# A change to a kernel

A Trainium2 kernel in Tile for eight cores. Each change is traced through the code before it is run; then its result is given, and at the end why.

## The inputs

From the reference program:

~~~python
D_MODEL = 1024
BATCH = 1
SEQ = 512
DEPTH = 2
HEAD_DIM = 64
BLOCK = 128
A_HEADS = 8
A_PATTERNS = ((128, 1), (512, 4), (2048, 16))
A_WIDTH = A_HEADS * HEAD_DIM
B_HEADS = 4
B_QK_DIM = HEAD_DIM
B_V_DIM = 2 * HEAD_DIM
B_WIDTH = B_HEADS * B_V_DIM
C_HEADS = 8
C_Q_RANK = 768
C_KV_RANK = 256
C_NOPE = 64
C_ROPE = 32
C_V = 64
C_WIDTH = C_HEADS * C_V
ROPE_THETA = 10000.0
REL_BUCKETS = 32
REL_MAX_DIST = 2048
IN_SIZES = (A_WIDTH, A_WIDTH, A_WIDTH,
            2 * B_HEADS * B_QK_DIM, 2 * B_HEADS * B_QK_DIM, B_WIDTH,
            C_Q_RANK, C_KV_RANK, C_ROPE)
D_IN = 3 * A_WIDTH + 4 * B_HEADS * B_QK_DIM + B_WIDTH + C_Q_RANK + C_KV_RANK + C_ROPE
N_BRANCH = 3
FFN_HIDDEN = -(-8 * D_MODEL // (3 * 256)) * 256
EPS = 1e-6
NEG = -1e30
kernel_name = 'hybrid_gated_dilated_diff_mla_block'
_drawn_inputs = setup_float32
def setup_float32(seed: int = 0) -> dict:
    key = jax.random.key(0)
    ks = jax.random.split(key, 24)
    f32 = jnp.float32
    def nrm(k, shape, scale):
        return jax.random.normal(k, shape, f32) * scale
    def gain(k, shape):
        return 1.0 + 0.05 * jax.random.normal(k, shape, f32)
    return {
        'x': nrm(ks[0], (BATCH, SEQ, D_MODEL), 1.0),
        'rel_bias_table': nrm(ks[1], (REL_BUCKETS, A_HEADS + B_HEADS), 0.5),
        'ln_mix_g': gain(ks[2], (DEPTH, D_MODEL)),
        'w_in': nrm(ks[3], (DEPTH, D_MODEL, D_IN), D_MODEL ** -0.5),
        'lambda_q1': nrm(ks[4], (DEPTH, B_QK_DIM), 0.1),
        'lambda_k1': nrm(ks[5], (DEPTH, B_QK_DIM), 0.1),
        'lambda_q2': nrm(ks[6], (DEPTH, B_QK_DIM), 0.1),
        'lambda_k2': nrm(ks[7], (DEPTH, B_QK_DIM), 0.1),
        'diff_subln_g': gain(ks[8], (DEPTH, B_V_DIM)),
        'mla_q_norm_g': gain(ks[9], (DEPTH, C_Q_RANK)),
        'w_uq': nrm(ks[10], (DEPTH, C_Q_RANK, C_HEADS * (C_NOPE + C_ROPE)), C_Q_RANK ** -0.5),
        'mla_kv_norm_g': gain(ks[11], (DEPTH, C_KV_RANK)),
        'w_ukv': nrm(ks[12], (DEPTH, C_KV_RANK, C_HEADS * (C_NOPE + C_V)), C_KV_RANK ** -0.5),
        'w_gate': nrm(ks[13], (DEPTH, D_MODEL, N_BRANCH * D_MODEL), D_MODEL ** -0.5),
        'b_gate': nrm(ks[14], (DEPTH, N_BRANCH * D_MODEL), 0.1),
        'w_br_a': nrm(ks[15], (DEPTH, A_WIDTH, D_MODEL), A_WIDTH ** -0.5),
        'w_br_b': nrm(ks[16], (DEPTH, B_WIDTH, D_MODEL), B_WIDTH ** -0.5),
        'w_br_c': nrm(ks[17], (DEPTH, C_WIDTH, D_MODEL), C_WIDTH ** -0.5),
        'w_o': nrm(ks[18], (DEPTH, D_MODEL, D_MODEL), D_MODEL ** -0.5),
        'ln_ffn_g': gain(ks[19], (DEPTH, D_MODEL)),
        'w_ffn_gate': nrm(ks[20], (DEPTH, D_MODEL, FFN_HIDDEN), D_MODEL ** -0.5),
        'w_ffn_up': nrm(ks[21], (DEPTH, D_MODEL, FFN_HIDDEN), D_MODEL ** -0.5),
        'w_ffn_down': nrm(ks[22], (DEPTH, FFN_HIDDEN, D_MODEL), FFN_HIDDEN ** -0.5),
        'final_norm_g': gain(ks[23], (D_MODEL,)),
    }
def setup_float32(seed=0):
    import zlib
    import numpy as np
    out = dict(_drawn_inputs(seed))
    spreads = {}
    factors = {'mla_q_norm_g': 8.0, 'mla_kv_norm_g': 5.442}
    for name, (base, spread) in spreads.items():
        noise = np.random.default_rng([zlib.crc32(name.encode()), seed]).standard_normal(out[name].shape)
        drawn = base * np.exp(spread * noise) if base else spread * noise
        out[name] = __import__('jax').numpy.asarray(drawn.astype(out[name].dtype))
    for name, factor in factors.items():
        out[name] = (out[name] * factor).astype(out[name].dtype)
    return out
def setup_inputs():
    return {k: jnp.asarray(v).astype(jnp.bfloat16) for k, v in setup_float32(0).items()}
~~~

## The kernel

This version passes the check below. Parts that the changes do not touch are left out, as marked.

~~~python
import math
import numpy as np
from concourse import bass, mybir
AX8 = ("core_a", "core_b", "hbm")
F32 = mybir.dt.float32
F32R = mybir.dt.float32r
F16 = mybir.dt.float16
BF = mybir.dt.bfloat16
ALU = mybir.AluOpType
ACT = mybir.ActivationFunctionType
AXL = mybir.AxisListType
NEG = -1e30
def input_shard_spec():
    s3 = (None, None, AX8)
    return {
        "x": s3, "w_o": s3, "w_br_a": s3, "w_br_b": s3, "w_br_c": s3,
        "w_ffn_gate": s3, "w_ffn_up": s3, "w_uq": s3, "w_ukv": s3,
        "w_ffn_down": (None, AX8, None),
        "ln_mix_g": (None, AX8), "ln_ffn_g": (None, AX8),
        "mla_q_norm_g": (None, AX8), "mla_kv_norm_g": (None, AX8),
        "final_norm_g": (AX8,),
    }
def _bucket(d):
    d = np.maximum(d, 0)
    lr = (np.log(np.maximum(d, 1).astype(np.float32) / np.float32(16)) / np.float32(math.log(2048 / 16))).astype(np.float32)
    large = np.minimum(16 + (lr * np.float32(16)).astype(np.int32), 31)
    return np.where(d < 16, d, large)
def _consts():
    e = np.arange(640)
    d = 511 - e
    b = _bucket(d)
    oh = np.zeros((34, 640), np.float32)
    oh[b, e] = 8.0
    c = ((d >= 0) & (d <= 128)).astype(np.float64) + ((d >= 0) & (d % 4 == 0)) + ((d >= 0) & (d % 16 == 0))
    oh[32] = np.where(c > 0, 8.0 * np.log(np.maximum(c, 1.0)), NEG)
    oh[33] = np.where(d >= 0, 0.0, NEG)
    pos = np.arange(512, dtype=np.float32)
    inv = np.float32(10000.0) ** (-np.arange(0, 32, 2, dtype=np.float32) / np.float32(32))
    ang = (pos[:, None] * inv[None, :]).astype(np.float32)
    cos, sin = np.cos(ang), np.sin(ang)
    cs = np.concatenate([cos, cos], 1).reshape(4, 128, 32).transpose(1, 0, 2).reshape(128, 128)
    sn = np.concatenate([-sin, sin], 1).reshape(4, 128, 32).transpose(1, 0, 2).reshape(128, 128)
    p = np.arange(128)
    mask = np.where(p[:, None] >= p[None, :], 0.0, NEG)
    pack = np.concatenate([np.eye(128), cs, sn, mask, np.eye(128)[::-1]], 1).astype(np.float32)
    return oh, pack
def kernel(tc, ins, outs):
    nc = tc.nc
    ins = {k: v[(slice(None),) * len(v.shape)] for k, v in ins.items()}
    pid = nc.partition_id()
    oh_np, pack_np = _consts()
    oh_d = nc.inline_tensor(oh_np, name="oh_c")
    pack_d = nc.inline_tensor(pack_np, name="pack_c")
    g_dram = nc.dram_tensor("g_bias", [2, 640], F32)
    from contextlib import ExitStack
    with ExitStack() as es:
        wp = es.enter_context(tc.sbuf_pool(name="wp", bufs=1))
        cp = es.enter_context(tc.sbuf_pool(name="cp", bufs=1))
        tp = es.enter_context(tc.sbuf_pool(name="tp", bufs=2))
        pm = es.enter_context(tc.psum_pool(name="pm", bufs=3))
        pa = es.enter_context(tc.psum_pool(name="pa", bufs=2))
        p1 = es.enter_context(tc.psum_pool(name="p1", bufs=1))
        def mm(name):
            return pm.tile([128, 512], F32, name=name, tag="mm")
        def sm_(name):
            return p1.tile([128, 512], F32, name=name, tag="sm")
        xt = cp.tile([128, 4, 128], BF, name="xt")
        nc.sync.dma_start(out=xt[:], in_=ins["x"][0].rearrange("(a p) f -> p a f", p=128))
        pack = cp.tile([128, 640], F32, name="pack")
        nc.scalar.dma_start(out=pack[:], in_=pack_d[:, :])
        gb = cp.tile([128, 16], BF, name="gb")
        nc.vector.memset(gb[:], 0.0)
        nc.scalar.dma_start(out=gb[:, 0:2], in_=ins["ln_mix_g"].rearrange("l p -> p l"))
        nc.scalar.dma_start(out=gb[0:96, 2:4], in_=ins["mla_q_norm_g"].rearrange("l p -> p l"))
        nc.scalar.dma_start(out=gb[96:128, 2:4], in_=ins["mla_kv_norm_g"].rearrange("l p -> p l"))
        tabs = cp.tile([32, 2], BF, name="tabs")
        tab = ins["rel_bias_table"]
        oh = cp.tile([34, 640], F32, name="oh")
        lt = cp.tile([1, 4, 2, 64], BF, name="lt")
# ... lines 80 to 82 left out
        def load_small():
            nc.sync.dma_start(out=gb[:, 4:6], in_=ins["ln_ffn_g"].rearrange("l p -> p l"))
            nc.sync.dma_start(out=gb[:, 6:7], in_=ins["final_norm_g"].rearrange("(p o) -> p o", o=1))
            nc.sync.dma_start(out=gb[:, 7:9], in_=ins["diff_subln_g"].rearrange("l p -> p l"))
            for br in range(3):
                nc.sync.dma_start(out=gb[:, 9 + 2 * br:11 + 2 * br],
                                  in_=ins["b_gate"][:, bass.ds(pid * 128 + 1024 * br, 128)].rearrange("l p -> p l"))
            for j, n in enumerate(("lambda_q1", "lambda_k1", "lambda_q2", "lambda_k2")):
                nc.sync.dma_start(out=lt[:, j], in_=ins[n].unsqueeze(0))
        def kp(ap):
            return ap.rearrange("(k p) c -> p k c", p=128)
        W = []
        for l in range(2):
            w = {}
            for n, sh in (("c", [128, 8, 128]), ("q", [128, 8, 128]), ("k", [128, 8, 128]), ("v", [128, 8, 256]),
                          ("g", [128, 3, 8, 128]), ("u", [128, 8, 256]), ("ac", [128, 8, 128]), ("b", [128, 4, 128]),
                          ("o", [128, 8, 128]), ("fg", [128, 8, 384]), ("fu", [128, 8, 384]), ("fd", [128, 3, 1024])):
                w[n] = W[0][n] if l and n[0] == "f" else wp.tile(sh, BF, name=f"w{n}{l}")
            W.append(w)
        def dep(dma, gate):
            if gate is not None:
                tc.add_manual_dep(dma.ins, gate.ins.name,
                                  mybir.DependencyInfo(mybir.DependencyClass.Sync, mybir.DependencyReason.DATA), reason="throttle")
        def load(l, names, gate=None):
            w = W[l]
            wi = ins["w_in"][l]
            def ld(out, in_):
                dep(nc.sync.dma_start(out=out, in_=in_), gate)
            for n in names:
                if n == "c":
                    ld(w["c"][:, :, 0:96], kp(wi[:, bass.ds(pid * 96 + 3072, 96)]))
                    ld(w["c"][:, :, 96:128], kp(wi[:, bass.ds(pid * 32 + 3840, 32)]))
                elif n == "q":
                    ld(w["q"][:, :, 0:64], kp(wi[:, bass.ds(pid * 64, 64)]))
                    ld(w["q"][:, :, 64:128], kp(wi[:, bass.ds(pid * 64 + 1536, 64)]))
                elif n == "k":
                    ld(w["k"][:, :, 0:64], kp(wi[:, bass.ds(pid * 64 + 512, 64)]))
                    ld(w["k"][:, :, 64:128], kp(wi[:, bass.ds(pid * 64 + 2048, 64)]))
                elif n == "v":
                    ld(w["v"][:, :, 0:128], kp(wi[:, bass.ds((pid // 2) * 128 + 2560, 128)]))
                    ld(w["v"][:, :, 128:192], kp(wi[:, bass.ds(pid * 64 + 1024, 64)]))
                    ld(w["v"][:, :, 192:224], kp(wi[:, 4096:4128]))
                    nc.vector.tensor_copy(out=w["v"][:, :, 224:240], in_=w["v"][:, :, 208:224])
                    nc.vector.tensor_copy(out=w["v"][:, :, 240:256], in_=w["v"][:, :, 192:208])
                elif n == "u":
                    ld(w["u"][0:96, :, 0:96], ins["w_uq"][l].rearrange("(k p) c -> p k c", p=96))
                    ld(w["u"][96:128, :, 128:256], ins["w_ukv"][l].rearrange("(k p) c -> p k c", p=32))
                    nc.vector.tensor_copy(out=w["u"][0:96, :, 96:112], in_=w["u"][0:96, :, 80:96])
                    nc.vector.tensor_copy(out=w["u"][0:96, :, 112:128], in_=w["u"][0:96, :, 64:80])
                elif n == "g":
                    for br in range(3):
                        ld(w["g"][:, br], kp(ins["w_gate"][l][:, bass.ds(pid * 128 + 1024 * br, 128)]))
                elif n == "ac":
                    ld(w["ac"][0:64], ins["w_br_a"][l].rearrange("(k p) c -> p k c", p=64))
                    ld(w["ac"][64:128], ins["w_br_c"][l].rearrange("(k p) c -> p k c", p=64))
                elif n == "b":
                    ld(w["b"][:], kp(ins["w_br_b"][l]))
                elif n == "o":
                    ld(w["o"][:], kp(ins["w_o"][l]))
                elif n == "fg":
                    ld(w["fg"][:, :, 0:352], kp(ins["w_ffn_gate"][l]))
                elif n == "fu":
                    ld(w["fu"][:, :, 0:352], kp(ins["w_ffn_up"][l]))
                elif n == "fd":
                    ld(w["fd"][:, 0:2], ins["w_ffn_down"][l][0:256].rearrange("(k p) c -> p k c", p=128))
                    ld(w["fd"][0:96, 2], ins["w_ffn_down"][l][256:352])
        load(0, ["c"])
        warm = cp.tile([128, 1], F32, name="warm")
# ... lines 151 to 155 left out
        idbf = cp.tile([128, 128], BF, name="idbf")
        nc.vector.tensor_copy(out=idbf[:], in_=id32)
        id16 = cp.tile([128, 128], F16, name="id16")
        nc.vector.tensor_copy(out=id16[:], in_=id32)
        ones16 = cp.tile([128, 128], F16, name="ones16")
        nc.vector.memset(ones16[:], 1.0)
        onesbf = cp.tile([128, 2], BF, name="onesbf")
        nc.vector.memset(onesbf[:], 1.0)
        sel = cp.tile([128, 2], BF, name="sel")
# ... lines 165 to 167 left out
        mh = cp.tile([128, 8], F32, name="mh")
        nc.vector.memset(mh[:], -0.5)
        inv_n = cp.tile([128, 2, 2], F32, name="inv_n")
        nc.vector.memset(inv_n[:, :, 0:1], 1.0 / 768)
        nc.vector.memset(inv_n[:, :, 1:2], 1.0 / 256)
        gv = cp.tile([128, 16], F32, name="gv")
        nc.vector.tensor_copy(out=gv[:, 0:4], in_=gb[:, 0:4])
        H = range(2)
        def pair(name, sh, dt):
            return [cp.tile(sh, dt, name=f"{name}{h}") for h in H]
        X = pair("X", [128, 256], F32)
        xg_all = pair("xg_all", [128, 8, 256], F16)
        st_all = pair("st_all", [128, 8, 2], F32)
        cq_all = pair("cq_all", [128, 8, 256], F16)
        cst_all = pair("cst_all", [128, 8, 4], F32)
        ob_all = pair("ob_all", [128, 8, 32], F16)
        yb_all = pair("yb_all", [128, 8, 4, 32], F16)
        yac_all = pair("yac_all", [128, 8, 256], F16)
        mg_all = pair("mg_all", [128, 8, 256], F16)
        xf_all = pair("xf_all", [128, 8, 256], F16)
        sf_all = pair("sf_all", [128, 8, 2], F32)
        pt_all = cq_all
        h2 = pair("h2", [128, 8, 256], F16)
        part = h2
        so_all = pair("so_all", [128, 8, 2], F32)
        xo_all = xg_all
        tab_ab = cp.tile([128, 2, 512], F32, name="tab_ab")
        tab_c = cp.tile([128, 512], F32, name="tab_c")
        TB = {"A": tab_ab[:, 0], "B": tab_ab[:, 1], "C": tab_c[:]}
        nlam = cp.tile([128, 2], F32, name="nlam")
        shared = [t[:] for g in (xg_all, st_all, cq_all, cst_all, ob_all, yb_all, yac_all, mg_all, xf_all, sf_all, so_all) for t in g]
        cc = es.enter_context(tc.collective(replica_groups=[list(range(8))], shared_outs=shared, sems=48))
        semi = iter(cc.sems)
        def gather(dst, src, pat="R p f -> S p R f"):
            s = next(semi)
            cc.remote_dma_broadcast_einops(dst, src, remote_sem=s, repeat=pat)
            cc.wait_inc(s, 16, acquire=[dst])
        def a2a(dst, src, pat):
            s = next(semi)
            cc.remote_dma_broadcast_einops(dst, src, remote_sem=s, rearrange=pat)
            cc.wait_inc(s, 16, acquire=[dst])
        gate = {}
        KV = []
        for l in range(2):
            kA = cp.tile([128, 512], F16, name=f"kA{l}")
            kB = cp.tile([128, 512], F16, name=f"kB{l}")
            V = cp.tile([128, 4, 320], F16, name=f"V{l}")
            Q = cp.tile([128, 512], F16, name=f"Q{l}")
            kcat = cp.tile([128, 4, 96], F32, name=f"kcat{l}")
            KV.append((Q, kA, kB, V, kcat))
        def zeros(l):
            Q, kA, kB, V, kcat = KV[l]
            e = nc.vector if l else nc.gpsimd
            e.memset(W[l]["u"][:], 0.0)
            e.memset(kA[64:128, :], 0.0)
            e.memset(kB[0:64, :], 0.0)
            e.memset(V[:, :, 192:256], 0.0)
        zeros(0)
        for h in H:
            px = mm("px")
            for a in range(2):
                nc.tensor.matmul(px[:, 128 * a:128 * a + 128], xt[:, 2 * h + a], idbf[:], start=True, stop=True)
            nc.vector.tensor_copy(out=X[h][:], in_=px[:, 0:256])
        def ffn_pads():
            if True:
                nc.vector.memset(W[0]["fg"][:, :, 352:384], 0.0)
                nc.vector.memset(W[0]["fu"][:, :, 352:384], 0.0)
                nc.vector.memset(W[0]["fd"][96:128, 2, :], 0.0)
        gate = {}
        tabr = []
        def prep_bias1():
            tabsel = cp.tile([34, 2], F32, name="tabsel")
            sel34 = cp.tile([34, 2], F32, name="sel34")
            nc.vector.tensor_copy(out=tabsel[0:32, :], in_=tabs[:])
            nc.vector.tensor_copy(out=tabsel[32:34, :], in_=pack[0:2, 0:2])
            gsb = cp.tile([2, 640], F32, name="gsb")
            for a, b in ((0, 512), (512, 640)):
                gp = mm("gps")
                nc.tensor.matmul(gp[0:2, 0:b - a], tabsel[:], oh[:, a:b], start=True, stop=True)
                nc.vector.tensor_copy(out=gsb[:, a:b], in_=gp[0:2, 0:b - a])
            nc.sync.dma_start(out=g_dram[:, :], in_=gsb[:])
            base = g_dram[:, :]
            src = bass.AP(base.tensor, 0, [[1, 128], [640, 2], [1, 512]])
            for j in range(2):
                tr = tp.tile([128, 512], F32, name="tr", tag="L")
                nc.sync.dma_start(out=tr[:], in_=src[:, j])
                tabr.append(tr)
        def prep_bias2():
            i0 = nc.vector.tensor_copy(out=gv[:, 4:16], in_=gb[:, 4:16])
            dep(i0, gate["kv", 0, 0])
            for l in range(2):
                li = 0.8 - 0.6 * math.exp(-0.3 * l)
                nc.vector.tensor_scalar(gv[:, 7 + l:8 + l], gv[:, 7 + l:8 + l], 1.0 - li, None, op0=ALU.mult)
            nc.vector.tensor_scalar(gv[:, 9:15], gv[:, 9:15], 0.5, None, op0=ALU.mult)
            for j in range(2):
                tr = tabr[j]
                fl = mm("flip")
                nc.tensor.matmul(fl[:], pack[:, 512:640], tr[:], start=True, stop=True)
                nc.vector.tensor_copy(out=tab_ab[:, j], in_=fl[:])
            nc.vector.memset(tab_c[:, 0:384], 0.0)
            nc.vector.tensor_copy(out=tab_c[:, 384:512], in_=pack[:, 384:512])
            lp = cp.tile([1, 2, 2, 64], F32, name="lp")
            for j in range(2):
                i1 = nc.vector.tensor_tensor(out=lp[:, j], in0=lt[:, 2 * j], in1=lt[:, 2 * j + 1], op=ALU.mult)
                dep(i1, gate["kv", 0, 0])
            ls = cp.tile([1, 2, 2], F32, name="ls")
            nc.vector.tensor_reduce(out=ls[:], in_=lp[:], axis=AXL.X, op=ALU.add)
            le = cp.tile([1, 2, 2], F32, name="le")
            nc.scalar.activation(le[:], ls[:], ACT.Exp)
            ln = cp.tile([1, 2], F32, name="ln")
            nc.vector.tensor_tensor(out=ln[:], in0=le[:, 1], in1=le[:, 0], op=ALU.subtract)
            for l in range(2):
                li = 0.8 - 0.6 * math.exp(-0.3 * l)
                nc.vector.tensor_scalar(ln[:, l:l + 1], ln[:, l:l + 1], -li, None, op0=ALU.add)
            one1 = cp.tile([1, 128], F32, name="one1")
            nc.vector.memset(one1[:], 1.0)
            lps = mm("lps")
            nc.tensor.matmul(lps[:, 0:2], one1[:], ln[:], start=True, stop=True)
            nc.vector.tensor_copy(out=nlam[:], in_=lps[:, 0:2])
        def rsqrt(x, n, name):
            r = tp.tile([128, n], F32, name=name, tag=name)
            nc.gpsimd.tensor_tensor(out=r[:], in0=x, in1=mh[:, 0:n], op=ALU.pow)
            return r
        def send_x(h, gcol, dst, st_dst):
            xg = tp.tile([128, 256], F16, name="xg", tag="xg")
            g = nc.vector.tensor_scalar(xg[:], X[h][:], gv[:, gcol:gcol + 1], None, op0=ALU.mult)
            gather(dst[h][:], xg[:])
            send_stats(h, st_dst)
            return g
        def send_stats(h, st_dst):
            sq = tp.tile([128, 256], BF, name="sq", tag="sq")
            nc.scalar.activation(sq[:], X[h][:], ACT.Square)
            ps = sm_("ssq")
            for a in range(2):
                nc.tensor.matmul(ps[:, a:a + 1], sq[:, 128 * a:128 * a + 128], onesbf[:, 0:1], start=True, stop=True)
            st = tp.tile([128, 2], F32, name="st", tag="st")
            nc.vector.tensor_copy(out=st[:], in_=ps[:, 0:2])
            gather(st_dst[h][:], st[:])
        def rstd_tok(st_all_h, name, hx):
            s = tp.tile([128, 2], F32, name=name + "s", tag=name + "s" + hx)
            nc.vector.tensor_reduce(out=s[:], in_=st_all_h[:].rearrange("p r a -> p a r"), axis=AXL.X, op=ALU.add)
            ms = tp.tile([128, 2], F32, name=name + "m", tag=name + "m" + hx)
            nc.vector.tensor_scalar(ms[:], s[:], 1.0 / 1024, 1e-6, op0=ALU.mult, op1=ALU.add)
            r = rsqrt(ms[:], 2, name + "r" + hx)
            return ms, r
        def rstd_bcast(r, name, dt, hx):
            ps = sm_("rb_ps")
            for a in range(2):
                dg = tp.tile([128, 128], F16, name="dg", tag="dg")
                nc.vector.tensor_scalar(dg[:], id16[:], r[:, a:a + 1], None, op0=ALU.mult)
                nc.tensor.matmul(ps[:, 128 * a:128 * a + 128], ones16[:], dg[:], start=True, stop=True)
            rb = tp.tile([128, 256], dt, name=name, tag=name + hx)
            nc.scalar.copy(rb[:], ps[:, 0:256])
            return rb
        def attn(i, q_ap, k_ap, tb, scale, v_fn, o_evac):
            n = 128 * (i + 1)
            S = pa.tile([128, 512], F32, name="S", tag="s")
            nc.tensor.matmul(S[:, 0:n], q_ap, k_ap(n), start=True, stop=True)
            L = tp.tile([128, 512], F32, name="L", tag="L")
            nm = tp.tile([128, 1], F32, name="nm", tag="nm")
            nc.vector.tensor_tensor_reduce(out=L[:, 0:n], in0=S[:, 0:n], in1=tb[:, 512 - n:512], scale=-scale,
                                           scalar=3e38, op0=ALU.add, op1=ALU.min, accum_out=nm[:])
            P = tp.tile([128, 512], F16, name="P", tag="P")
            sm = tp.tile([128, 1], F32, name="sm", tag="sm")
            nc.scalar.activation(P[:, 0:n], L[:, 0:n], ACT.Exp, bias=nm[:], scale=-1.0, accum_out=sm[:])
            rs = tp.tile([128, 1], F32, name="rs", tag="rs")
            nc.vector.reciprocal(rs[:], sm[:])
            dg = tp.tile([128, 128], F16, name="dga", tag="dga")
            nc.vector.tensor_scalar(dg[:], id16[:], rs[:], None, op0=ALU.mult)
            PT = p1.tile([128, 512], F32, name="PT", tag="pt")
            for kb in range(i + 1):
                nc.tensor.matmul(PT[:, 128 * kb:128 * kb + 128], P[:, 128 * kb:128 * kb + 128], dg[:], start=True, stop=True)
            pt = tp.tile([128, 512], F16, name="pts", tag="pts")
            nc.scalar.copy(pt[:, 0:n], PT[:, 0:n])
            O = p1.tile([128, 512], F32, name="O", tag="o")
            for kb in range(i + 1):
                nc.tensor.matmul(O[:, 0:128], v_fn(kb), pt[:, 128 * kb:128 * kb + 128], start=(kb == 0), stop=(kb == i))
            o_evac(O)
        st8 = [dict(), dict()]
        def C(l, h):
            w = W[l]
            pc = mm("pc")
            for R in range(8):
                nc.tensor.matmul(pc[:, 0:256], w["c"][:, R], xg_all[h][:, R], start=(R == 0), stop=(R == 7))
            cg = tp.tile([128, 256], F16, name="cg", tag="cg")
            gate["c", l, h] = nc.scalar.activation(cg[:], pc[:, 0:256], ACT.Copy, scale=gv[:, 2 + l:3 + l])
            gather(cq_all[h][:], cg[:])
            sq = tp.tile([128, 256], BF, name="sqc", tag="sqc")
            nc.scalar.activation(sq[:], pc[:, 0:256], ACT.Square)
            ps = sm_("cssq")
            for a in range(2):
                nc.tensor.matmul(ps[:, 2 * a:2 * a + 2], sq[:, 128 * a:128 * a + 128], sel[:], start=True, stop=True)
            st = tp.tile([128, 4], F32, name="cst", tag="cst")
            nc.vector.tensor_copy(out=st[:], in_=ps[:, 0:4])
            gather(cst_all[h][:], st[:])
        def N(l, h):
            st8[h]["msx"], st8[h]["rx"] = rstd_tok(st_all[h], "rx", str(h))
            st8[h]["rbx"] = rstd_bcast(st8[h]["rx"], "rbx", F32, str(h))
        def QK(l, h):
# ... lines 367 to 379 left out
        def VV(l, h):
# ... lines 381 to 383 left out
            kr = tp.tile([128, 2, 64], F32, name="kr", tag="kr")
# ... lines 385 to 393 left out
        def rope(out, x, xs, h):
            t1 = tp.tile([128, 2, 32], F32, name="t1", tag="t1")
            t2 = tp.tile([128, 2, 32], F32, name="t2", tag="t2")
            nc.vector.tensor_tensor(out=t1[:], in0=x, in1=rcs[:, 2 * h:2 * h + 2], op=ALU.mult)
            nc.vector.tensor_tensor(out=t2[:], in0=xs, in1=rsn[:, 2 * h:2 * h + 2], op=ALU.mult)
            return nc.vector.tensor_tensor(out=out, in0=t1[:], in1=t2[:], op=ALU.add)
        def B(l, h):
            Q, kA, kB, V, kcat = KV[l]
            oB = tp.tile([128, 256], F16, name="oB", tag="oB")
            def ev(O, a):
                gate["b", l, h] = nc.scalar.copy(oB[:, 128 * a:128 * a + 128], O[:, 0:128])
            for a in range(2):
                i = 2 * h + a
                attn(i, Q[:, 128 * i:128 * i + 128], lambda n: kB[:, 0:n], TB["B"], 0.125,
                     lambda kb: V[:, kb, 0:128], lambda O, a=a: ev(O, a))
            a2a(ob_all[h][:], oB[:], "R p (S f) -> S p R f")
        def A(l, h):
            Q, kA, kB, V, kcat = KV[l]
            yac = st8[h]["yac"] = tp.tile([128, 256], F16, name="yac", tag="yac")
            for a in range(2):
                i = 2 * h + a
                attn(i, Q[:, 128 * i:128 * i + 128], lambda n: kA[:, 0:n], TB["A"], 0.125,
                     lambda kb: V[:, kb, 128:256],
                     lambda O, a=a: nc.scalar.copy(yac[0:64, 128 * a:128 * a + 128], O[0:64, 0:128]))
        def BC(l, h):
            ob = tp.tile([128, 4, 32], F32, name="ob", tag="ob")
# ... lines 420 to 422 left out
            sq = tp.tile([128, 128], BF, name="sqb", tag="sqb")
# ... lines 424 to 426 left out
            ms = tp.tile([128, 1], F32, name="msb", tag="msb")
            nc.vector.tensor_scalar(ms[:], ps[:, 0:1], 1.0 / 128, 1e-6, op0=ALU.mult, op1=ALU.add)
            r = rsqrt(ms[:], 1, "rb1")
            dg = tp.tile([128, 128], F16, name="dgb", tag="dgb")
# ... lines 431 to 433 left out
            yb = tp.tile([128, 128], F16, name="yb", tag="yb")
# ... lines 435 to 438 left out
        def G(l, h):
            w = W[l]
            for br in range(3):
                pg = mm("pg")
                for R in range(8):
                    nc.tensor.matmul(pg[:, 0:256], w["g"][:, br, R], xg_all[h][:, R], start=(R == 0), stop=(R == 7))
                z = tp.tile([128, 256], F32, name="z", tag="z")
                nc.vector.tensor_tensor(out=z[:], in0=pg[:, 0:256], in1=st8[h]["rbx"][:], op=ALU.mult)
                t = tp.tile([128, 256], F16, name=f"tg{br}", tag=f"tg{br}")
                nc.scalar.activation(t[:], z[:], ACT.Tanh, bias=gv[:, 9 + 2 * br + l:10 + 2 * br + l], scale=0.5)
                st8[h]["tg", br] = t
        def U(l, h):
# ... lines 451 to 453 left out
            s = tp.tile([128, 2, 2], F32, name="cs_s", tag="cs_s")
# ... lines 455 to 457 left out
            ms = tp.tile([128, 2, 2], F32, name="cs_m", tag="cs_m")
# ... lines 459 to 462 left out
            qc = tp.tile([128, 2, 128], F32, name="qc", tag="qc")
# ... lines 464 to 481 left out
        def CA(l, h):
            Q, kA, kB, V, kcat = KV[l]
            qCT, kCT = KC[l]
            yac = st8[h]["yac"]
            for a in range(2):
                i = 2 * h + a
                attn(i, qCT[:, 128 * i:128 * i + 128], lambda n: kCT[:, 0:n], TB["C"], 96.0 ** -0.5,
                     lambda kb: V[:, kb, 192:320],
                     lambda O, a=a: nc.scalar.copy(yac[64:128, 128 * a:128 * a + 128], O[64:128, 0:128]))
            gather(yac_all[h][:], yac[:])
        def BR(l, h):
            w = W[l]
            tg = [st8[h]["tg", br] for br in range(3)]
            mt = tp.tile([128, 256], F32, name="mt", tag="mt")
            m2 = tp.tile([128, 256], F32, name="m2", tag="m2")
            m3 = tp.tile([128, 256], F32, name="m3", tag="z")
            mg = tp.tile([128, 256], F16, name="mg", tag="mg")
# ... lines 499 to 511 left out
        def O_(l, h):
            w = W[l]
            po = mm("po")
            for R in range(8):
                nc.tensor.matmul(po[:, 0:256], w["o"][:, R], mg_all[h][:, R], start=(R == 0), stop=(R == 7))
            nc.vector.scalar_tensor_tensor(out=X[h][:], in0=po[:, 0:256], scalar=0.5, in1=X[h][:], op0=ALU.mult, op1=ALU.add)
            gate["xf", l, h] = send_x(h, 4 + l, xf_all, sf_all)
        def FN(l, h):
            _, rf = rstd_tok(sf_all[h], "rf", str(h))
            rb = rstd_bcast(rf, "rbf", F16, str(h))
            for c in range(2):
                nc.vector.tensor_tensor(out=h2[h][:, 4 * c:4 * c + 4], in0=xf_all[h][:, 4 * c:4 * c + 4],
                                        in1=rb[:].unsqueeze(1).to_broadcast([128, 4, 256]), op=ALU.mult)
        def FG(l, h):
            w = W[l]
            hid = st8[h]["hid"] = tp.tile([128, 3, 256], F16, name="hid", tag="hid")
            for m in range(3):
# ... lines 529 to 531 left out
                t = tp.tile([128, 256], F16, name="ft", tag="ft")
                nc.scalar.activation(t[:], pg[:, 0:256], ACT.Tanh, scale=0.5)
                sg = tp.tile([128, 256], F32, name="sg", tag="sg")
# ... lines 535 to 539 left out
        def FD(l, h):
            w = W[l]
            hid = st8[h]["hid"]
            for s2 in range(4):
# ... lines 544 to 551 left out
                else:
                    nc.vector.tensor_scalar(o, pd[:], 0.5, None, op0=ALU.mult)
            a2a(pt_all[h][:], part[h][:], "R p S f -> S p R f")
        def R_(l, h):
            pr = mm("pr")
            for R in range(8):
                nc.tensor.matmul(pr[:, 0:256], id16[:], pt_all[h][:, R], start=(R == 0), stop=(R == 7))
            nc.vector.tensor_tensor(out=X[h][:], in0=pr[:, 0:256], in1=X[h][:], op=ALU.add)
            if l == 0:
                gate["xg", 1, h] = send_x(h, 1, xg_all, st_all)
        def F1(h):
            xg = tp.tile([128, 256], F16, name="xg", tag="xg")
            nc.vector.tensor_scalar(xg[:], X[h][:], gv[:, 6:7], None, op0=ALU.mult)
            pf = mm("pf")
            for a in range(2):
                nc.tensor.matmul(pf[:, 128 * a:128 * a + 128], xg[:, 128 * a:128 * a + 128], id16[:], start=True, stop=True)
            fx = tp.tile([128, 256], F16, name="fx", tag="fx")
            nc.vector.tensor_copy(out=fx[:], in_=pf[:, 0:256])
            gather(xo_all[h][:], fx[:])
            send_stats(h, so_all)
        def F2(h):
            _, r = rstd_tok(so_all[h], "ro", str(h))
            xv = xo_all[h][:].rearrange("p r (a f) -> p a r f", a=2)
            for a in range(2):
                ot = tp.tile([128, 8, 128], BF, name="ot", tag="L")
                nc.vector.tensor_scalar(ot[:], xv[:, a], r[:, a:a + 1], None, op0=ALU.mult)
                (nc.sync if a else nc.scalar).dma_start(out=outs[0][0, 256 * h + 128 * a:256 * h + 128 * a + 128, :],
                                                        in_=ot[:].rearrange("p r f -> p (r f)"))
        KC = []
        for l in range(2):
            KC.append((cp.tile([96, 512], F32R, name="qCT", tag="qCT"), cp.tile([96, 512], F32R, name="kCT", tag="kCT")))
        es.enter_context(tc.manual_schedule(engines={mybir.EngineType.Pool, mybir.EngineType.SP}))
        load(0, ["q", "k"])
        g0 = send_x(0, 0, xg_all, st_all)
        prep_bias1()
        load(0, ["v"])
        load_small()
        g1 = send_x(1, 0, xg_all, st_all)
        C(0, 0)
        N(0, 0)
# ... lines 592 to 597 left out
        ffn_pads()
        load(0, ["g"], gate["c", 0, 1])
        for l in range(2):
            if l:
# ... lines 602 to 636 left out
            if l == 0:
                load(1, ["k", "v"], gate["xf", 0, 1])
            FD(l, 0)
            FN(l, 1)
            if l == 0:
                load(1, ["u", "g"], gate["pt", 0, 0])
            R_(l, 0)
            FG(l, 1)
            if l:
                F1(0)
            else:
                load(1, ["ac", "b", "o"], gate["xg", 1, 0])
                C(1, 0)
                N(1, 0)
                QK(1, 0)
                VV(1, 0)
            FD(l, 1)
            R_(l, 1)
        F2(0)
        F1(1)
        F2(1)
~~~

## The check

Each version is built for the chip and then run in the instruction-level simulator with its race detector on. The run must end, and the outputs must be finite and agree with the reference within bounds. A version can fail by a data race, a semaphore race, a deadlock, NaN or inf, wrong values, a read of memory that it has not written, or a refusal by the build. The simulator fills memory that was never written with NaN and refuses most reads of bytes that still belong to an earlier tile. Tile gives a tile its slot at its first write; tiles of one tag take their slots in the order in which the code first writes them, while other ready work may be reordered; a deadlock over slots is found when the kernel is built.

## Change 1, to the kernel above

~~~diff
--- before.py
+++ after.py
@@ -44,6 +44,230 @@
     mask = np.where(p[:, None] >= p[None, :], 0.0, NEG)
     pack = np.concatenate([np.eye(128), cs, sn, mask, np.eye(128)[::-1]], 1).astype(np.float32)
     return oh, pack
+class _Tile:
+    def __init__(self, plan, tag, bufs, fixed, psum):
+        self.plan, self.tag, self.bufs, self.fixed, self.psum = plan, tag, bufs, fixed, psum
+        self.buf = 0 if fixed else None
+        self.acc = []
+    def __getitem__(self, key):
+        return _View(self, (("__getitem__", (key,)),))
+class _View:
+    def __init__(self, tile, ops):
+        self.tile, self.ops = tile, ops
+    def _add(self, name, *a, **k):
+        return _View(self.tile, self.ops + ((name, a, k),))
+    def __getitem__(self, key):
+        return _View(self.tile, self.ops + (("__getitem__", (key,)),))
+    def rearrange(self, *a, **k):
+        return self._add("rearrange", *a, **k)
+    def unsqueeze(self, d):
+        return self._add("unsqueeze", d)
+    def to_broadcast(self, s):
+        return self._add("to_broadcast", s)
+    def bitcast(self, dt):
+        return self._add("bitcast", dt)
+    def real(self, buf=None):
+        x = self.tile.bufs[self.tile.buf if buf is None else buf]
+        for o in self.ops:
+            x = getattr(x, o[0])(*o[1], **(o[2] if len(o) > 2 else {}))
+        return x
+def _region(ap):
+    dims = [list(d) for d in ap.ap]
+    ps, pc = dims[0]
+    p0, f0 = (ap.offset // ps, ap.offset % ps) if ps else (0, ap.offset)
+    idx = np.zeros(1, np.int64) + f0
+    for s, c in dims[1:]:
+        idx = (idx[:, None] + s * np.arange(c)[None, :]).reshape(-1)
+    return p0, p0 + pc, np.unique(idx)
+def _size(ap):
+    n = 1
+    for s, c in list(ap.ap)[1:]:
+        n *= c
+    return n
+class _Node:
+    __slots__ = ("eng", "call", "args", "kw", "preds", "succs", "dur", "lat", "fifo", "pri", "tiles", "start", "end", "ins", "gates", "npred",
+                 "ready", "self_lat")
+class _Eng:
+    def __init__(self, plan, name):
+        self._p, self._n = plan, name
+    def __getattr__(self, meth):
+        def f(*a, **k):
+            return self._p.op(self._n, meth, a, k)
+        return f
+class _Plan:
+    def __init__(self, nc, tc):
+        self.nc, self.tc = nc, tc
+        self.nodes, self.tags, self.cc, self.sems = [], {}, None, None
+        for n in ("tensor", "vector", "scalar", "gpsimd", "sync"):
+            setattr(self, n, _Eng(self, n))
+    def fixed(self, real):
+        return _Tile(self, None, [real], True, False)
+    def tile(self, tag, bufs, psum=False):
+        return _Tile(self, tag, bufs, False, psum)
+    def op(self, eng, meth, a, k, outs=None):
+        nd = _Node()
+        nd.eng, nd.call, nd.args, nd.kw, nd.gates = eng, meth, a, k, []
+        nd.preds, nd.succs, nd.tiles, nd.fifo, nd.ins = set(), [], [], 0.0, None
+        views = [v for v in list(a) + list(k.values()) if isinstance(v, _View)]
+        out = [k["out"]] if "out" in k else [a[0]]
+        if k.get("accum_out") is not None:
+            out.append(k["accum_out"])
+        out = [o for o in out if isinstance(o, _View)]
+        n = len(self.nodes)
+        for v in views:
+            wr = any(v is o for o in out)
+            p0, p1, idx = _region(v.real(0))
+            t = v.tile
+            if not t.fixed and t not in nd.tiles:
+                nd.tiles.append(t)
+            for (m, q0, q1, jdx, w2, e2) in t.acc:
+                if not (wr or w2) or m == n:
+                    continue
+                if t.psum and eng != e2:
+                    nd.preds.add(m)
+                elif p0 < q1 and q0 < p1 and np.intersect1d(idx, jdx, assume_unique=True).size:
+                    nd.preds.add(m)
+            t.acc.append((n, p0, p1, idx, wr, eng))
+        self._cost(nd, out, views)
+        self.nodes.append(nd)
+        return n
+    def _cost(self, nd, out, views):
+        e = nd.eng
+        nd.lat, nd.self_lat = 0.2, 0.0
+        o = out[0].real(0) if out else None
+        N = _size(o) if o is not None else 0
+        src = [v for v in views if not any(v is x for x in out)]
+        if nd.call == "send":
+            nd.dur, nd.lat = 0.05, 0.4
+            s = nd.args[1].real(0)
+            nd.fifo = _size(s) * 128 * (8 if nd.args[2] == "repeat" else 1) * (2 if s.dtype == F16 else 4) / 340e3
+        elif nd.call == "dma_start":
+            ap = nd.kw["in_"] if isinstance(nd.kw["out"], _View) else nd.kw["out"]
+            ap = ap.real(0) if isinstance(ap, _View) else ap
+            b = 1
+            for s, c in list(ap.ap):
+                b *= c
+            b *= 4 if ap.dtype == F32 else 2
+            run = list(ap.ap)[-1]
+            nd.dur, nd.lat = 0.6, 2.3
+            nd.fifo = b / (330e3 if run[0] == 1 and run[1] >= 256 else 175e3)
+        elif e == "tensor":
+            dts = [v.real(0).dtype for v in src]
+            nd.dur = N * (4 if F32 in dts else 1) / 2150.0 + 0.003
+        elif e == "vector":
+            r = [v.real(0).dtype for v in src]
+            ps = any(v.tile.psum for v in views)
+            f = 1.0 if ps or F32 in r else (0.3 if nd.call != "tensor_tensor" else 0.55)
+            nd.dur, nd.self_lat = 0.07 + N * f / 960.0, 0.13
+        elif e == "scalar":
+            extra = sum(isinstance(nd.kw.get(x), _View) for x in ("bias", "scale", "accum_out"))
+            nd.dur, nd.self_lat = 0.06 + N / 1200.0 + 0.12 * extra, 0.13
+        else:
+            nd.dur = (0.35 + 0.16 * N) if nd.call == "tensor_tensor" else 0.1 + N / 900.0
+    def gather(self, dst, src, mode, pat):
+        return self.op("gpsimd", "send", (dst, src, mode, pat), {})
+    def solve(self):
+        import heapq
+        N = self.nodes
+        for i, nd in enumerate(N):
+            for g in nd.gates:
+                nd.preds.add(g)
+            for m in nd.preds:
+                N[m].succs.append(i)
+        for i in range(len(N) - 1, -1, -1):
+            nd = N[i]
+            nd.pri = nd.dur + max((N[s].pri + (nd.fifo + nd.lat if N[s].eng != nd.eng or nd.fifo else nd.self_lat) for s in nd.succs), default=0)
+            nd.npred, nd.ready = len(nd.preds), 0.0
+        left, owner, bfree = {}, {}, {}
+        uses = {}
+        for nd in N:
+            for t in nd.tiles:
+                uses[id(t)] = uses.get(id(t), 0) + 1
+        cand = {e: set() for e in ("tensor", "vector", "scalar", "gpsimd", "sync")}
+        free = {e: 0.0 for e in cand}
+        fifo = 0.0
+        for i, nd in enumerate(N):
+            if not nd.npred:
+                cand[nd.eng].add(i)
+        order = []
+        def earliest(i):
+            nd = N[i]
+            t = nd.ready
+            for x in nd.tiles:
+                if x.buf is None:
+                    best = None
+                    for b in range(len(x.bufs)):
+                        key = (x.tag, b)
+                        if owner.get(key) is None:
+                            f = bfree.get(key, 0.0)
+                            best = f if best is None else min(best, f)
+                    if best is None:
+                        return None
+                    t = max(t, best)
+            return t
+        while any(cand.values()):
+            best = None
+            for e, c in cand.items():
+                lo = []
+                for i in c:
+                    t = earliest(i)
+                    if t is not None:
+                        lo.append((max(t, free[e]), -N[i].pri, i))
+                if not lo:
+                    continue
+                x = min(lo)
+                if best is None or x[:2] < best[0][:2]:
+                    best = (x, e)
+            assert best is not None, "no buffer can be freed"
+            (t, _, i), e = best
+            nd = N[i]
+            cand[e].discard(i)
+            for x in nd.tiles:
+                if x.buf is None:
+                    bs = [(bfree.get((x.tag, b), 0.0), b) for b in range(len(x.bufs)) if owner.get((x.tag, b)) is None]
+                    x.buf = min(bs)[1]
+                    owner[(x.tag, x.buf)] = x
+                    left[id(x)] = [uses[id(x)], 0.0]
+            nd.start = t
+            free[e] = t + nd.dur
+            nd.end = t + nd.dur
+            if nd.fifo:
+                fifo = max(fifo, nd.end + 0.35) + nd.fifo
+                nd.end = fifo
+            for x in nd.tiles:
+                l = left[id(x)]
+                l[0] -= 1
+                l[1] = max(l[1], nd.end + nd.lat)
+                if not l[0]:
+                    owner[(x.tag, x.buf)] = None
+                    bfree[(x.tag, x.buf)] = l[1]
+            for s in nd.succs:
+                sn = N[s]
+                sn.npred -= 1
+                sn.ready = max(sn.ready, nd.end + (nd.lat if sn.eng != nd.eng or nd.fifo else nd.self_lat))
+                if not sn.npred:
+                    cand[sn.eng].add(s)
+            order.append(i)
+        assert len(order) == len(N)
+        self.order = sorted(order, key=lambda i: (N[i].start, order.index(i))) if False else order
+    def issue(self):
+        nc, tc, N = self.nc, self.tc, self.nodes
+        def r(v):
+            return v.real() if isinstance(v, _View) else v
+        for i in self.order:
+            nd = N[i]
+            if nd.call == "send":
+                dst, src = r(nd.args[0]), r(nd.args[1])
+                s = next(self.sems)
+                nd.ins = self.cc.remote_dma_broadcast_einops(dst, src, remote_sem=s, **{nd.args[2]: nd.args[3]})
+                self.cc.wait_inc(s, 16, acquire=[dst])
+                continue
+            f = getattr(getattr(nc, nd.eng), nd.call)
+            nd.ins = f(*[r(v) for v in nd.args], **{k: r(v) for k, v in nd.kw.items()})
+            for g in nd.gates:
+                if N[g].eng != nd.eng:
+                    tc.add_manual_dep(nd.ins.ins, N[g].ins.ins.name,
+                                      mybir.DependencyInfo(mybir.DependencyClass.Sync, mybir.DependencyReason.DATA), reason="throttle")
 def kernel(tc, ins, outs):
     nc = tc.nc
     ins = {k: v[(slice(None),) * len(v.shape)] for k, v in ins.items()}
@@ -54,16 +278,34 @@
     g_dram = nc.dram_tensor("g_bias", [2, 640], F32)
     from contextlib import ExitStack
     with ExitStack() as es:
-        wp = es.enter_context(tc.sbuf_pool(name="wp", bufs=1))
-        cp = es.enter_context(tc.sbuf_pool(name="cp", bufs=1))
-        tp = es.enter_context(tc.sbuf_pool(name="tp", bufs=2))
-        pm = es.enter_context(tc.psum_pool(name="pm", bufs=3))
-        pa = es.enter_context(tc.psum_pool(name="pa", bufs=2))
-        p1 = es.enter_context(tc.psum_pool(name="p1", bufs=1))
+        sb = es.enter_context(tc.sbuf_pool(name="sb", bufs=1))
+        pp = es.enter_context(tc.psum_pool(name="pp", bufs=1))
+        rnc, nc = nc, _Plan(nc, tc)
+        class cp:
+            @staticmethod
+            def tile(sh, dt, name, tag=None):
+                if tag in nc.tags:
+                    return nc.tags[tag]
+                t = nc.fixed(sb.tile(sh, dt, name=name))
+                if tag:
+                    nc.tags[tag] = t
+                return t
+        wp = cp
+        BUFS = {"sg": 6}
+        class tp:
+            @staticmethod
+            def tile(sh, dt, name, tag):
+                if tag not in nc.tags:
+                    nc.tags[tag] = [sb.tile(sh, dt, name=f"{tag}_{j}") for j in range(BUFS.get(tag, 2))]
+                return nc.tile(tag, nc.tags[tag])
+        PS = {t: [pp.tile([128, 512], F32, name=f"ps_{t}{j}") for j in range(n)]
+              for t, n in (("mm", 3), ("s", 2), ("pt", 1), ("so", 2))}
+        def ps_(tag):
+            return nc.tile("P" + tag, PS[tag], True)
         def mm(name):
-            return pm.tile([128, 512], F32, name=name, tag="mm")
+            return ps_("mm")
         def sm_(name):
-            return p1.tile([128, 512], F32, name=name, tag="sm")
+            return ps_("so")
         xt = cp.tile([128, 4, 128], BF, name="xt")
         nc.sync.dma_start(out=xt[:], in_=ins["x"][0].rearrange("(a p) f -> p a f", p=128))
         pack = cp.tile([128, 640], F32, name="pack")
@@ -99,10 +341,9 @@
                           ("o", [128, 8, 128]), ("fg", [128, 8, 384]), ("fu", [128, 8, 384]), ("fd", [128, 3, 1024])):
                 w[n] = W[0][n] if l and n[0] == "f" else wp.tile(sh, BF, name=f"w{n}{l}")
             W.append(w)
-        def dep(dma, gate):
+        def dep(n, gate):
             if gate is not None:
-                tc.add_manual_dep(dma.ins, gate.ins.name,
-                                  mybir.DependencyInfo(mybir.DependencyClass.Sync, mybir.DependencyReason.DATA), reason="throttle")
+                nc.nodes[n].gates.append(gate)
         def load(l, names, gate=None):
             w = W[l]
             wi = ins["w_in"][l]
@@ -195,17 +436,11 @@
         tab_c = cp.tile([128, 512], F32, name="tab_c")
         TB = {"A": tab_ab[:, 0], "B": tab_ab[:, 1], "C": tab_c[:]}
         nlam = cp.tile([128, 2], F32, name="nlam")
-        shared = [t[:] for g in (xg_all, st_all, cq_all, cst_all, ob_all, yb_all, yac_all, mg_all, xf_all, sf_all, so_all) for t in g]
-        cc = es.enter_context(tc.collective(replica_groups=[list(range(8))], shared_outs=shared, sems=48))
-        semi = iter(cc.sems)
+        shared = [t[:].real() for g in (xg_all, st_all, cq_all, cst_all, ob_all, yb_all, yac_all, mg_all, xf_all, sf_all, so_all) for t in g]
         def gather(dst, src, pat="R p f -> S p R f"):
-            s = next(semi)
-            cc.remote_dma_broadcast_einops(dst, src, remote_sem=s, repeat=pat)
-            cc.wait_inc(s, 16, acquire=[dst])
+            return nc.gather(dst, src, "repeat", pat)
         def a2a(dst, src, pat):
-            s = next(semi)
-            cc.remote_dma_broadcast_einops(dst, src, remote_sem=s, rearrange=pat)
-            cc.wait_inc(s, 16, acquire=[dst])
+            return nc.gather(dst, src, "rearrange", pat)
         gate = {}
         KV = []
         for l in range(2):
@@ -240,17 +475,18 @@
             sel34 = cp.tile([34, 2], F32, name="sel34")
             nc.vector.tensor_copy(out=tabsel[0:32, :], in_=tabs[:])
             nc.vector.tensor_copy(out=tabsel[32:34, :], in_=pack[0:2, 0:2])
-            gsb = cp.tile([2, 640], F32, name="gsb")
+            gst = []
             for a, b in ((0, 512), (512, 640)):
                 gp = mm("gps")
                 nc.tensor.matmul(gp[0:2, 0:b - a], tabsel[:], oh[:, a:b], start=True, stop=True)
-                nc.vector.tensor_copy(out=gsb[:, a:b], in_=gp[0:2, 0:b - a])
-            nc.sync.dma_start(out=g_dram[:, :], in_=gsb[:])
+                gsb = tp.tile([128, 512], F32, name="gsb", tag="L")
+                nc.vector.tensor_copy(out=gsb[0:2, 0:b - a], in_=gp[0:2, 0:b - a])
+                gst.append(nc.sync.dma_start(out=g_dram[:, a:b], in_=gsb[0:2, 0:b - a]))
             base = g_dram[:, :]
             src = bass.AP(base.tensor, 0, [[1, 128], [640, 2], [1, 512]])
             for j in range(2):
                 tr = tp.tile([128, 512], F32, name="tr", tag="L")
-                nc.sync.dma_start(out=tr[:], in_=src[:, j])
+                dep(nc.sync.dma_start(out=tr[:], in_=src[:, j]), gst[1])
                 tabr.append(tr)
         def prep_bias2():
             i0 = nc.vector.tensor_copy(out=gv[:, 4:16], in_=gb[:, 4:16])
@@ -321,7 +557,7 @@
             return rb
         def attn(i, q_ap, k_ap, tb, scale, v_fn, o_evac):
             n = 128 * (i + 1)
-            S = pa.tile([128, 512], F32, name="S", tag="s")
+            S = ps_("s")
             nc.tensor.matmul(S[:, 0:n], q_ap, k_ap(n), start=True, stop=True)
             L = tp.tile([128, 512], F32, name="L", tag="L")
             nm = tp.tile([128, 1], F32, name="nm", tag="nm")
@@ -334,12 +570,12 @@
             nc.vector.reciprocal(rs[:], sm[:])
             dg = tp.tile([128, 128], F16, name="dga", tag="dga")
             nc.vector.tensor_scalar(dg[:], id16[:], rs[:], None, op0=ALU.mult)
-            PT = p1.tile([128, 512], F32, name="PT", tag="pt")
+            PT = ps_("pt")
             for kb in range(i + 1):
                 nc.tensor.matmul(PT[:, 128 * kb:128 * kb + 128], P[:, 128 * kb:128 * kb + 128], dg[:], start=True, stop=True)
             pt = tp.tile([128, 512], F16, name="pts", tag="pts")
             nc.scalar.copy(pt[:, 0:n], PT[:, 0:n])
-            O = p1.tile([128, 512], F32, name="O", tag="o")
+            O = ps_("so")
             for kb in range(i + 1):
                 nc.tensor.matmul(O[:, 0:128], v_fn(kb), pt[:, 128 * kb:128 * kb + 128], start=(kb == 0), stop=(kb == i))
             o_evac(O)
@@ -573,14 +809,13 @@
             _, r = rstd_tok(so_all[h], "ro", str(h))
             xv = xo_all[h][:].rearrange("p r (a f) -> p a r f", a=2)
             for a in range(2):
-                ot = tp.tile([128, 8, 128], BF, name="ot", tag="L")
-                nc.vector.tensor_scalar(ot[:], xv[:, a], r[:, a:a + 1], None, op0=ALU.mult)
+                ot = h2[h][:, 4 * a:4 * a + 4].rearrange("p r f -> p (r f)").rearrange("p (r f) -> p r f", f=128).bitcast(BF)
+                nc.vector.tensor_scalar(ot, xv[:, a], r[:, a:a + 1], None, op0=ALU.mult)
                 (nc.sync if a else nc.scalar).dma_start(out=outs[0][0, 256 * h + 128 * a:256 * h + 128 * a + 128, :],
-                                                        in_=ot[:].rearrange("p r f -> p (r f)"))
+                                                        in_=ot.rearrange("p r f -> p (r f)"))
         KC = []
         for l in range(2):
             KC.append((cp.tile([96, 512], F32R, name="qCT", tag="qCT"), cp.tile([96, 512], F32R, name="kCT", tag="kCT")))
-        es.enter_context(tc.manual_schedule(engines={mybir.EngineType.Pool, mybir.EngineType.SP}))
         load(0, ["q", "k"])
         g0 = send_x(0, 0, xg_all, st_all)
         prep_bias1()
@@ -655,3 +890,8 @@
         F2(0)
         F1(1)
         F2(1)
+        nc.solve()
+        with tc.collective(replica_groups=[list(range(8))], shared_outs=shared, sems=48) as cc:
+            nc.cc, nc.sems = cc, iter(cc.sems)
+            with tc.manual_schedule():
+                nc.issue()
~~~

### Trace

1. The diff, in its order.
 - `_Tile`, `_View`, `_region`, `_Node`, `_Eng`, `_Plan` are new: every `nc.<engine>` call is recorded as a node, list-scheduled by `solve()`, then emitted by `issue()`.
 - The pools become `sb` and `pp` with bufs=1. `tp` tags become two fixed tiles each (`sg` six). PSUM becomes mm 3, s 2, pt 1, so 2.
 - `dep` becomes a list of node gates, and `shared` uses `.real()`.
 - `gather` and `a2a` become recorded `send` nodes.
 - `prep_bias1` stages `gsb` in two tiles of tag L, uses two DRAM stores, and gates the `tr` loads on `gst[1]`.
 - `attn` takes S, PT and O from `ps_`.
 - `F2` puts `ot` into `h2[h]`.
 - The two-engine manual schedule goes. At the end `solve()` runs, then the collective opens, then a full `manual_schedule()` surrounds `issue()`.

2. PSUM space. Each tile `[128, 512]` F32 is 2048 bytes, one bank; 3 + 2 + 1 + 2 = 8 banks, exactly what exists. No two plan tiles share a bank.

3. SBUF growth. `sg` gains four buffers of 256 × 4 = 1024 bytes, 4 KiB. The `gsb` tile of 640 × 4 = 2560 bytes goes. `ot` was 2048 bytes in tag L, which stays at 2048. Growth is about 1.5 KiB; the total cannot be formed with lines left out.

4. `F2`'s new operand. `h2[h][:, 4a:4a+4]` is 4 × 256 = 1024 F16 elements, viewed as [8, 128] and bitcast to BF of equal width. `h2` was last read by the `part` send of `FD(1, h)`. That node is in `t.acc`, and the write overlaps it, so it is a pred. The order of issue is right, and the tile framework sees the same real tile. This closes.

5. Collectives. Are the waits still matched across cores? `issue()` draws `s = next(self.sems)`, sends, and at once does `wait_inc(s, 16, acquire=[dst])`. The plan has no input that differs by core (`pid` appears only inside DRAM slices), so every core uses the same semaphore for the same transfer. 48 semaphores cover the same number of sends as before. Peers' reads of a reused landing buffer precede the next remote write by data. `F1` overwrites `xg_all` only after `R_(1, h)`, which needs all peers' FFN parts, which need their gates from `xg_all`. Closed.

6. Slot deadlock in `solve()`. Could `assert best is not None` fire? In `attn`, L is needed before P, P and `dga` before PT, then `pts`, then O. Each holder waits only for later stages, so that chain drains. In `FG`, three `pg` tiles may fill mm, and each can leave through `ft` and `sg`. Six `sg` buffers hold three for each half, so the `pu` groups can follow. No cycle is visible in printed lines; the rest is not printed.

7. `g_dram` ordering. `g_dram` is no `_View`, so no preds come from it. Each load carries `dep(nc.sync.dma_start(out=tr[:], in_=src[:, j]), gst[1])`. That orders it after the store of columns 512:640 only. `tr` row p reads elements p to p+511, so it also needs columns 0:512, which `gst[0]` writes. `gst[0]` has no successors, so its `pri` is its `dur`, 0.6, the lowest on the sync list. Weight loads and `load_small` DMAs, 0.6 each, win every tie against it. The second `tr` may wait for an L buffer that the first `gsb` holds, but the first `tr` can take the buffer that `gst[1]` frees. So `tr[0]` can be emitted before `gst[0]` if the sync list stays busy until `gst[1]` has landed. That takes the fifo backlog plus 2.3. It is a real hole, but whether it opens depends on timing and on unseen loads.

8. Accumulation order in PSUM. What orders two matmuls of the tensor engine in one tile? The rule is `if t.psum and eng != e2: nd.preds.add(m)`, otherwise an overlap test of partitions and columns. Two TensorE groups in disjoint columns of one bank get no edge. The PSUM page of the Trainium skill says that a first matmul clears the written bits of the whole 2 KiB bank in the quadrants it writes. On the chip a group still open there then overwrites its partial sum on its next matmul, and no error is raised.

9. Do such groups occur? Single-group tiles (`pc`, `pg`, `po`, `pr`) use columns 0:256 with one chain and are safe. `px`, `PT`, `pf` and `rb_ps` hold several regions but each is one complete matmul; cleared bits do no harm. `O` is one chain over `kb`. `FD` is different. Its evacuation reads the full `pd[:]`, 512 columns. `hid` is `[128, 3, 256]`, so one moving operand gives 256 columns, and `w["fd"]` is `[128, 3, 1024]`, contracted over three chunks m. With `for s2 in range(4)` and `part` of eight blocks of 256, each `pd` holds two blocks j = 0, 1, each summed over m = 0, 1, 2. The matmul lines themselves are left out, so their start flags cannot be read. The ordinary form is a start at m = 0 of each block.

10. The schedule of one `pd`, by hand. Each chain: m0 to m1 to m2 to the evacuation. A tensor node's `self_lat` is 0.0 and `dur` is 256/2150 + 0.003 = 0.122, so with tail T the priorities are T+0.366, T+0.244 and T+0.122 in both blocks.
 - Trip 1, all of `hid` ready: j0m0 and j1m0 tie, and the index picks j0m0.
 - Trip 2: j0m1 has T+0.244 and j1m0 has T+0.366 at the same start time, so j1m0 goes. Its start flag clears the bank's bits, those of columns 0:256 included.
 - Trip 3: j0m1 finds clear bits and overwrites; the product of m = 0 is lost.
 - Last trips: j1m1, j0m2 and j1m2 add correctly.
 If `hid` arrives chunk by chunk, j0m0 and j1m0 become ready together and the same order results.

11. Does anything restore the order? `order` is emitted as is, and `manual_schedule()` keeps that order on every engine. TensorE writes land in issue order. No unwritten bytes are read in this path and no race exists, so on the chip the damage is a finite wrong sum: block j = 0 of every `pd` lacks one of three chunks of the FFN contraction, in both layers.

12. Weighing. The interleaving in step 10 follows from the priority formula on any timing, given per-block start flags. On the chip it puts finite errors of large size into X. The store hole of step 7 would be met earlier in time, as unwritten `g_dram` read into the bias tables, but only on some timings. The escape would be hidden matmul lines that start only once per bank. The forecast is finite wrong values from split accumulation groups.

Verdict before the run: it gives wrong values (chance of passing: 17 in 100).

### Result

The version produced NaN or inf.

~~~text
concourse.bass_interp.WorkerFailure: Worker process crashed during simulation: 1 (exit code 1), 2 (exit code 1), 3 (exit code 1), 4 (exit code 1), 5 (exit code 1), 6 (exit code 1), 7 (exit code 1), 8 (exit code 1)
Worker 1 raised bass_rust.NonfiniteError: g_bias has 57408 nan elements, 87.59765625%
(The other workers' errors are in this exception's `raised`, and on stderr.)
~~~

## Trying a fix

Step 7 found it: `tr` row p lacks columns p to 511 of `g_bias`, so 512 - p elements; over 128 rows that is 57408 of 65536, 87.59765625%. Gate both loads on both stores. Steps 8 to 10 name another missing edge, between TensorE writes in one bank; it is added too.

~~~diff
--- before.py
+++ after.py
@@ -124,5 +124,5 @@
                 if not (wr or w2) or m == n:
                     continue
-                if t.psum and eng != e2:
+                if t.psum:
                     nd.preds.add(m)
                 elif p0 < q1 and q0 < p1 and np.intersect1d(idx, jdx, assume_unique=True).size:
@@ -487,5 +487,7 @@
             for j in range(2):
                 tr = tp.tile([128, 512], F32, name="tr", tag="L")
-                dep(nc.sync.dma_start(out=tr[:], in_=src[:, j]), gst[1])
+                tl = nc.sync.dma_start(out=tr[:], in_=src[:, j])
+                for g in gst:
+                    dep(tl, g)
                 tabr.append(tr)
         def prep_bias2():
~~~

Both stores now precede each `tr` load in the emitted order, so the framework sees both writes before the read. TensorE groups in one PSUM tile keep program order, which closes the likely split groups of `FD`. New edges only point to earlier nodes and add no space. In `rstd_bcast` the first `dg` keeps the higher priority, so its two buffers still drain. The risks left are slot cycles or orders in lines not printed. Chance of passing: 77 in 100.

The patched version passed the check.

The run confirms that ordering both stores before the loads cures the fault on `g_dram`; nothing was run on a chip. The plan's gate between two sync DMAs is still not emitted, so the wait comes from Tile's own tracking once the order is right. The PSUM edge was not tested alone. That `FD` needs it rests on left-out lines, and it gives up free reordering of TensorE writes within one tile.

## Why change 1 failed

`_Plan.op` makes edges only from a `_View`, and `g_dram` is none, so `gst[0]` had no successor. Tile makes a load wait only for stores emitted before it. Before the change, one store of all of `gsb` stood ahead of the loads.

On a chip this does harm: the load takes old DRAM contents for 0:512 as bias. The Trainium skill's DMA page adds that one queue does not order a read after a write.

The trace in hindsight. Step 12 ranked the hole of step 7 second, "only on some timings". `solve()` runs at build time on fixed costs, so its order is one fixed list. The printed code shows twenty ungated sync loads (`xt` 1, c 2, q 2, k 2, v 3, `load_small` 10), about 12 µs at 0.6 each, that all outrank a node without successors, against a store latency of 2.3 plus backlog. How many of them were still waiting when `gst[1]` had landed in the plan is not printed; that `tr` came before `gst[0]` is read from the count of NaN elements. Unwritten `g_dram` also means NaN, not finite values.

Steps 8 to 11 name a possible second fault, which the failing run never reached. The patched version orders TensorE writes of one PSUM tile, so it cannot show whether that fault was real, and step 10 rests on start flags that it could only suppose.

To carry over. When a DRAM scratch store is split in two under a home-made scheduler that does not track DRAM, check that every load is placed after each part it reads, and find out what makes it wait: the scheduler's own gate or the framework's tracking of the emitted order. Treat a store without successors as last in the list.
